# A change to a kernel

A Trainium2 kernel in Tile. Each change is traced through the code before it is run; then its result is given, and at the end why.

## The inputs

From the reference program:

~~~python
D_MODEL = 1024
BATCH = 1
SEQ = 256
DEPTH = 1
D_MIX = D_MODEL
ATT_WIDTH = D_MIX // 2
RET_WIDTH = D_MIX - ATT_WIDTH
ATT_HEADS = 8
ATT_KV_HEADS = 2
ATT_HEAD_DIM = ATT_WIDTH // ATT_HEADS
IDX_HEADS = 4
IDX_DIM = 64
TOPK_MAX = 256
Q_BLOCK = 128
RET_HEADS = 4
RET_HEAD_DIM = RET_WIDTH // RET_HEADS
RET_CHUNK = 128
ROPE_BASE = 10000.0
N_BUCKETS = 32
MAX_DISTANCE = 128
N_EXPERTS = 32
TOP_K = 4
D_FF = D_MODEL
SWIGLU_ALPHA = 1.702
SWIGLU_LIMIT = 7.0
MOE_BLOCK = 256
LN_EPS = 1e-5
DN_ALPHA = (2 * DEPTH) ** 0.25
DN_BETA = (8 * DEPTH) ** -0.25
IN_SPLITS = (ATT_WIDTH, ATT_KV_HEADS * ATT_HEAD_DIM, ATT_KV_HEADS * ATT_HEAD_DIM,
             IDX_HEADS * IDX_DIM, IDX_DIM, IDX_HEADS,
             RET_WIDTH, RET_WIDTH, RET_WIDTH, RET_WIDTH)
D_IN = sum(IN_SPLITS)
kernel_name = "dsa_retention_hybrid_moe_deepnorm"
_drawn_inputs = setup_inputs
def setup_inputs(seed: int = 0) -> dict:
    key = jax.random.key(seed)
    ks = jax.random.split(key, 20)
    f32 = jnp.float32
    D = D_MODEL
    nrm = lambda k, s: jax.random.normal(k, s, f32)
    col_scale = np.ones((D_IN,), np.float32)
    offs = np.concatenate([[0], np.cumsum(IN_SPLITS)])
    for j in (2, 8):
        col_scale[offs[j]:offs[j + 1]] = DN_BETA
    w_in = nrm(ks[3], (DEPTH, D, D_IN)) * D ** -0.5 * jnp.asarray(col_scale)
    return {
        "x": nrm(ks[0], (BATCH, SEQ, D)),
        "c": nrm(ks[1], (BATCH, D)),
        "rel_bias": nrm(ks[2], (N_BUCKETS, ATT_HEADS)) * 0.5,
        "w_ada": nrm(ks[4], (DEPTH, D, 6 * D)) * D ** -0.5 * 0.2,
        "b_ada": nrm(ks[5], (DEPTH, 6 * D)) * 0.01,
        "w_in": w_in,
        "ret_norm_g": 1.0 + 0.05 * nrm(ks[6], (DEPTH, RET_WIDTH)),
        "w_out": nrm(ks[7], (DEPTH, D_MIX, D)) * D_MIX ** -0.5 * DN_BETA,
        "ln1_g": 1.0 + 0.05 * nrm(ks[8], (DEPTH, D)),
        "ln1_b": 0.01 * nrm(ks[9], (DEPTH, D)),
        "w_router": nrm(ks[10], (DEPTH, D, N_EXPERTS)) * D ** -0.5,
        "b_router": 0.01 * nrm(ks[11], (DEPTH, N_EXPERTS)),
        "w_gate_up": nrm(ks[12], (DEPTH, N_EXPERTS, D, 2 * D_FF)) * D ** -0.5 * DN_BETA,
        "b_gate_up": 0.01 * nrm(ks[13], (DEPTH, N_EXPERTS, 2 * D_FF)),
        "w_down": nrm(ks[14], (DEPTH, N_EXPERTS, D_FF, D)) * D_FF ** -0.5 * DN_BETA,
        "b_down": 0.01 * nrm(ks[15], (DEPTH, N_EXPERTS, D)),
        "ln2_g": 1.0 + 0.05 * nrm(ks[16], (DEPTH, D)),
        "ln2_b": 0.01 * nrm(ks[17], (DEPTH, D)),
    }
def setup_inputs(seed=0):
    import zlib
    import numpy as np
    out = dict(_drawn_inputs(seed))
    spreads = {}
    factors = {'b_ada': 4.021,
     'ret_norm_g': 4.169,
     'ln1_b': 4.172,
     'b_router': 7.644,
     'b_gate_up': 25.749,
     'b_down': 8.0,
     'ln2_b': 5.761,
     'rel_bias': 2.757}
    for name, (base, spread) in spreads.items():
        noise = np.random.default_rng([zlib.crc32(name.encode()), seed]).standard_normal(out[name].shape)
        drawn = base * np.exp(spread * noise) if base else spread * noise
        out[name] = __import__('jax').numpy.asarray(drawn.astype(out[name].dtype))
    for name, factor in factors.items():
        out[name] = (out[name] * factor).astype(out[name].dtype)
    return out
~~~

## The kernel

This version passes the check below.

~~~python
import math
from contextlib import ExitStack
import numpy as np
import concourse.bass as bass
import concourse.tile as tile
from concourse import mybir
F32 = mybir.dt.float32
F32R = mybir.dt.float32r
I32 = mybir.dt.int32
AF = mybir.ActivationFunctionType
OP = mybir.AluOpType
AX = mybir.AxisListType
SEQ, D, H = 256, 1024, 8
E, FF, CAP = 32, 1024, 64
LIMIT = CAP
NEG, PICKED, PAD = -1.0e30, -3.0e38, 3.0e38
ALPHA = 2.0 ** 0.25
EPS = 1e-5
RING = 6
DBG = None
MODS = 2
SPLIT = 192
def constants():
    f = np.float32
    i = np.arange(128)
    ident = np.eye(128, dtype=f)
    flip = ident[::-1].copy()
    below = (i[:, None] < i[None, :]).astype(f)
    acausal = np.where(i[None, :] > i[:, None], f(NEG), f(0))
    inv = (f(1.0) / (f(10000.0) ** (np.arange(0, 128, 2, dtype=f) / f(128)))).astype(f)
    ang = (np.arange(SEQ, dtype=f)[:, None] * inv[None, :]).astype(f).T
    cos = np.concatenate([np.cos(ang), np.cos(ang)]).astype(f)
    sin = np.concatenate([np.sin(ang), -np.sin(ang)]).astype(f)
    cst = np.concatenate([ident, flip, below, acausal, cos, sin], 1)
    u = 255 - np.arange(384)
    n = np.maximum(u, 0)
    nf = np.maximum(n, 1).astype(f)
    large = 16 + (np.log(nf / f(16)) / f(math.log(8.0)) * f(16)).astype(np.int32)
    bucket = np.where(n < 16, n, np.minimum(large, 31))
    hot = np.zeros((33, 384), f)
    hot[bucket, np.arange(384)] = 1
    hot[:, u < 0] = 0
    hot[32, u < 0] = 1
    lg = np.log(1.0 - 2.0 ** (-5.0 - np.arange(4)))
    dec = np.zeros((1, 4 * 384))
    for h in range(4):
        dec[0, h * 384:h * 384 + 256] = np.exp(lg[h] * np.arange(256)) * 128 ** -0.5
        dec[0, h * 384 + 256:(h + 1) * 384] = np.exp(-lg[h] * i)
    return {"cst": cst.astype(f), "hot": hot, "dec": dec.astype(f)}
def layer(ctx, tc, t, out):
    nc = tc.nc
    V, A, G, T = nc.vector, nc.scalar, nc.gpsimd, nc.tensor
    keep = ctx.enter_context(tc.tile_pool(name="keep", bufs=1))
    ring = ctx.enter_context(tc.tile_pool(name="ring", bufs=RING))
    psum = ctx.enter_context(tc.tile_pool(name="psum", bufs=2, space=bass.MemoryType.PSUM))
    dram = ctx.enter_context(tc.tile_pool(name="dram", bufs=1, space=bass.MemoryType.DRAM))
    pre = ExitStack()
    wk = pre.enter_context(tc.tile_pool(name="wk", bufs=1))
    def dbg(name, ap):
        if DBG is not None and name in DBG:
            nc.gpsimd.dma_start(out=DBG[name], in_=ap)
    def ps(tag, shape=(128, 512), name=None):
        return psum.tile(list(shape), F32, name=name or "ps_" + tag, tag=tag, bufs=4 if tag == "g" else 2)
    def mm(o, l, r, start=True, stop=True):
        T.matmul(o, l, r, start=start, stop=stop)
    def sb(name, *shape, pool=None, dt=F32, bufs=1, tag=None):
        return (pool or wk).tile(list(shape), dt, name=name, tag=tag or name, bufs=bufs)
    load = nc.sync.dma_start
    small = A.dma_start
    def spare(name, i, dt=F32):
        return ring.tile([128, 2048], dt, name=name, tag=f"x{i}", bufs=1)
    def rtile():
        return ring.tile([128, 2048], F32, name="w", tag="w", bufs=RING)
    scr7 = spare("scr7", 7).rearrange("p (i c) -> p i c", i=4)
    scr8, scr9, scr10 = spare("scr8", 8), spare("scr9", 9), spare("scr10", 10)
    scr6 = spare("scr6", 6)
    ident = sb("ident", 128, 128, pool=keep)
    small(out=ident, in_=t["cst"][:, 0:128])
    c8 = sb("c8", 8, 128)
    small(out=c8, in_=t["c"].rearrange("o (k p) -> (o k) p", p=128))
    rel = sb("rel", 33, H)
    V.memset(rel[32:33], NEG)
    small(out=rel[0:32], in_=t["rel_bias"])
    hot = scr7[0:33, 0, 0:384]
    small(out=hot, in_=t["hot"])
    ones = sb("ones", 128, 128, pool=keep)
    G.memset(ones, 1.0)
    slots = sb("slots", 128, CAP, pool=keep)
    G.iota(slots, pattern=[[1, CAP]], base=1, channel_multiplier=0, allow_small_or_imprecise_dtypes=True)
    if LIMIT < CAP:
        G.memset(slots[:, LIMIT:], -1.0)
    epsc = sb("epsc", 128, 1, pool=keep)
    G.memset(epsc, EPS)
    sg = sb("sg", 8, 128)
    A.activation(sg, c8, AF.Silu)
    pc = ps("t")
    T.transpose(pc[:, 0:8], sg, ident[0:8, 0:8])
    cT = sb("cT", 128, 8, 32)
    V.tensor_copy(cT, pc[:, 0:8, None].to_broadcast([128, 8, 32]))
    mods, b_ada = {}, {}
    def mod_bias(part):
        b_ada[part] = sb("b_ada", 128, 512)
        G.memset(b_ada[part], 0.0)
        small(out=b_ada[part][0:128:32], in_=t["b_ada"][0, part * 2048:(part + 1) * 2048].rearrange("(a b) -> a b", b=512))
    def mod_step(part, k):
        if k == 0:
            mods[part] = ps("s", name="pm")
        pm = mods[part]
        w = rtile()
        load(out=w, in_=t["w_ada"][0, k * 128:(k + 1) * 128, part * 2048:(part + 1) * 2048])
        for j in range(4):
            mm(pm[32 * j:32 * j + 32], cT[:, k], w[:, j * 512:(j + 1) * 512], k == 0, k == 7)
    def mod_row(part):
        row = sb("modrow", 128, 512, pool=keep)
        V.tensor_add(row, mods[part], b_ada[part])
        return row
    def mod_cols(row, lo, n):
        pt = ps("t", (128, 4, 128), name="pmt")
        for b in range(4):
            T.transpose(pt[:, b], row[:, b * 128:(b + 1) * 128], ident)
        col = sb(f"mc{lo}{n}", 128, n, 4, bufs=2)
        V.tensor_copy(col, pt.rearrange("p b (j q) -> p j b q", q=32)[:, lo:lo + n, :, 0])
        return col
    def bcast_row(dst, row, j, add):
        pb = ps("t", name="pb")
        mm(pb, ident[:, 32 * j:32 * j + 1].to_broadcast([128, 128]), row)
        V.tensor_scalar(dst, pb, add, None, op0=OP.add)
    mod_bias(0)
    pf = ps("t")
    mm(pf[0:8, 0:384], rel, hot)
    f8 = scr7[0:8, 1, 0:384]
    V.tensor_copy(f8, pf[0:8, 0:384])
    fd = dram.tile([8, 384], F32, name="fd")
    nc.gpsimd.dma_start(out=fd, in_=f8)
    hank = sb("hank", 128, H, 256, tag="k8a")
    fap = fd[:]
    nc.gpsimd.dma_start(out=hank, in_=bass.AP(tensor=fap.tensor, offset=fap.offset, ap=[[1, 128], [384, H], [1, 256]]))
    dec = scr9[0:1, 0:1536]
    small(out=dec, in_=t["dec"])
    decay = scr8[:, 0:1024].rearrange("p (h c) -> p h c", h=4)
    for h in range(4):
        pd = ps("t", name="pd")
        mm(pd[:, 0:256], dec[:, h * 384 + 256:(h + 1) * 384], dec[:, h * 384:h * 384 + 256])
        A.activation(decay[:, h], pd[:, 0:256], AF.Copy)
    G.affine_select(decay[:, :, 0:128], decay[:, :, 0:128], pattern=[[0, 4], [1, 128]], base=0,
                    channel_multiplier=-1, compare_op=OP.is_ge, fill=0.0)
    ret_g = scr7[0:1, 2]
    small(out=ret_g, in_=t["ret_norm_g"])
    retg = scr9[:, 1536:2048]
    pb = ps("t")
    mm(pb, ones[0:1, :], ret_g)
    A.activation(retg, pb, AF.Copy)
    ln8 = sb("ln8", 16, 128)
    small(out=ln8[0:8], in_=t["ln1_g"].rearrange("o (k p) -> (o k) p", p=128))
    small(out=ln8[8:16], in_=t["ln1_b"].rearrange("o (k p) -> (o k) p", p=128))
    lnc = sb("lnc", 128, 16)
    pb = ps("t")
    T.transpose(pb[:, 0:16], ln8, ident[0:16, 0:16])
    A.activation(lnc, pb[:, 0:16], AF.Copy)
    cst = sb("cst", 128, 896)
    small(out=cst, in_=t["cst"][:, 128:1024])
    flip, below, acausal = cst[:, 0:128], cst[:, 128:256], cst[:, 256:384]
    cos, sin = cst[:, 384:640], cst[:, 640:896]
    xn = []
    for k in range(8):
        mod_step(0, k)
        if k in (3, 4):
            xs = sb(f"x{k - 3}", 128, D)
            load(out=xs, in_=t["x"][0, (k - 3) * 128:(k - 2) * 128, :])
            xn.append(xs)
    xT = []
    for b in range(8):
        if b % 2 == 0:
            xT.append(ps("g", (128, 2, 256), name="xT"))
        for s in range(2):
            T.transpose(xT[b // 2][:, b % 2, s * 128:(s + 1) * 128], xn[s][:, b * 128:(b + 1) * 128], ident)
    bias = sb("bias", 128, H, 256, pool=keep, tag="nn")
    for h in range(0, H, 2):
        pb = ps("t", (128, 2, 256), name="pbias")
        mm(pb, flip, hank[:, h:h + 2])
        A.activation(bias[:, h:h + 2], pb, AF.Copy)
    row = mod_row(0)
    ca = mod_cols(row, 0, 4)
    sha = ca[:, 0:2].rearrange("p a b -> p (a b)")
    sc1 = sb("sc1", 128, 8)
    V.tensor_scalar(sc1, ca[:, 2:4].rearrange("p a b -> p (a b)"), 1.0, None, op0=OP.add)
    hh = spare("hh", 0, F32R).rearrange("p (k t) -> p k t", k=8)
    hl = spare("hl", 1, F32R).rearrange("p (k t) -> p k t", k=8)
    for b in range(8):
        src = xT[b // 2][:, b % 2]
        if b % 2 == 0:
            f2 = sb("hfull", 128, 2, 256, bufs=2, tag="zT")
        f = f2[:, b % 2]
        A.activation(f, src, AF.Identity, bias=sha[:, b:b + 1], scale=sc1[:, b:b + 1])
        V.tensor_copy(hh[:, b], f)
        V.tensor_sub(hl[:, b], f, hh[:, b].bitcast(F32))
    queue = [(p, k) for p in (1, 2) for k in range(8)]
    def mod_next(n=1):
        for p, k in queue[:n]:
            mod_step(p, k)
        del queue[:n]
    nsplit = [0]
    def split(w, views):
        i = nsplit[0]
        nsplit[0] += 1
        hi = spare("whi", 2 + 2 * (i % 2), F32R)
        lo = spare("wlo", 3 + 2 * (i % 2), F32R)
        for src, dst in views:
            A.activation(dst(hi), src, AF.Copy)
            (G if i % 4 == 3 and i < 13 else V).tensor_tensor(dst(lo), src, dst(hi).bitcast(F32), op=OP.subtract)
        return hi, lo
    def w_in(c0, n):
        w = rtile()
        wv = w[:, 0:8 * n].rearrange("p (k c) -> p k c", k=8)
        load(out=wv, in_=t["w_in"][0, :, c0:c0 + n].rearrange("(k p) c -> p k c", p=128))
        hi, lo = split(w, [(w[:, 0:8 * n], lambda d: d[:, 0:8 * n])])
        return [d[:, 0:8 * n].rearrange("p (k c) -> p k c", k=8) for d in (hi, lo)]
    def w_in_q(r):
        w = rtile()
        wv = w.rearrange("p (k g c) -> p k g c", k=8, g=2)
        for g in range(2):
            load(out=wv[:, :, g], in_=t["w_in"][0, :, 256 * g + 64 * r:256 * g + 64 * r + 128]
                 .rearrange("(k p) c -> p k c", p=128))
        hi, lo = split(w, [(wv[:, :, :, 64 * b:64 * b + 64],
                            lambda d, b=b: d.rearrange("p (b k g c) -> p b k g c", b=2, k=8, g=2)[:, b])
                           for b in range(2)])
        return [d.rearrange("p (b k c) -> p b k c", b=2, k=8) for d in (hi, lo)]
    def proj_t(po, w, c0, m):
        hi, lo = w
        for k in range(8):
            mm(po, hi[:, k, c0:c0 + m], hh[:, k], k == 0, False)
            mm(po, hi[:, k, c0:c0 + m], hl[:, k], False, False)
        for k in range(8):
            mm(po, lo[:, k, c0:c0 + m], hh[:, k], False, k == 7)
    def proj_n(po, w, s):
        hi, lo = w
        ss = slice(s * 128, (s + 1) * 128)
        for k in range(8):
            mm(po, hh[:, k, ss], hi[:, k], k == 0, False)
            mm(po, hl[:, k, ss], hi[:, k], False, False)
        for k in range(8):
            mm(po, hh[:, k, ss], lo[:, k], False, k == 7)
    w = w_in(1024, 68)
    pk = ps("g")
    proj_t(pk[0:68, 0:256], w, 0, 68)
    w = w_in(768, 256)
    idx = scr6[:, 0:1024].rearrange("p (i c) -> p i c", i=4)
    kiT = idx[:, 2]
    V.tensor_copy(kiT[0:64], pk[0:64, 0:256])
    V.tensor_copy(kiT[64:128], pk[0:64, 0:256])
    wiT = idx[0:4, 3]
    A.activation(wiT, pk[64:68, 0:256], AF.Copy)
    pq = ps("g", (128, 2, 256), name="pq")
    for b in range(2):
        proj_t(pq[:, b], w, b * 128, 128)
    qiT = idx[:, 0:2]
    A.activation(qiT, pq, AF.Copy)
    pw = ps("t")
    for s in range(2):
        T.transpose(pw[:, 4 * s:4 * s + 4], wiT[:, s * 128:(s + 1) * 128], ident[0:4, 0:4])
    wi = sb("wi", 128, 8)
    V.tensor_scalar(wi, pw[:, 0:8], 0.0625, None, op0=OP.mult)
    score = []
    for s in range(2):
        n = 128 * (s + 1)
        rel_s = []
        for half in range(2):
            p_ = ps("g", (128, 2, 256), name="psc")
            for b in range(2):
                mm(p_[:, b, 0:n], qiT[half * 64:half * 64 + 64, b, s * 128:(s + 1) * 128],
                   kiT[half * 64:half * 64 + 64, 0:n])
            r = scr7[:, 2 * s + half].rearrange("p (b c) -> p b c", b=2)
            A.activation(r[:, :, 0:n], p_[:, :, 0:n], AF.Relu)
            rel_s.append(r)
        sc = sb(f"score{s}", 128, n)
        if s:
            G.memset(sc[:, 0:128], 0.0)
        G.tensor_copy(sc[:, n - 128:n], acausal)
        for h in range(4):
            V.scalar_tensor_tensor(sc, rel_s[h % 2][:, h // 2, 0:n], wi[:, 4 * s + h:4 * s + h + 1], sc,
                                   op0=OP.mult, op1=OP.add)
        score.append(sc)
        for r in range(8):
            best = sb("best", 128, 8, bufs=2)
            V.max(best, sc)
            V.match_replace(sc, best, sc, PICKED)
        V.tensor_scalar(sc, sc, PICKED, NEG, op0=OP.not_equal, op1=OP.mult)
    qaT = sb("qaT", 128, 4, 256, tag="k4a")
    for r in range(0, 4, 2):
        hi, lo = w_in_q(r)
        pq = ps("g", (128, 2, 256), name="pq")
        for b in range(2):
            proj_t(pq[:, b], (hi[:, b], lo[:, b]), 0, 128)
        A.activation(qaT[:, r:r + 2], pq, AF.Copy)
    mod_next()
    w = w_in(512, 256)
    pk = ps("g", (128, 2, 256), name="pk")
    for b in range(2):
        proj_t(pk[:, b], w, 128 * b, 128)
    kva = scr8[:, 1024:1536].rearrange("p (b c) -> p b c", b=2)
    A.activation(kva, pk, AF.Copy)
    kaT = kva[:, 0]
    pv = ps("t", name="pv")
    for s in range(2):
        T.transpose(pv[:, s * 128:(s + 1) * 128], kva[:, 1, s * 128:(s + 1) * 128], ident)
    va = sb("va", 128, 2, 128)
    A.activation(va, pv[:, 0:256].rearrange("p (s c) -> p s c", s=2), AF.Copy)
    rot = sb("rot", 128, 2, 4, 256, tag="k8c")
    def rotary(dst, c0, m):
        for b2 in range(2):
            mod_next(MODS)
            w = w_in(c0 + 256 * b2, 256)
            pr = ps("g", (128, 2, 256), name="pr")
            for b in range(2):
                proj_t(pr[:, b], w, b * 128, 128)
            a = scr8[:, 1536:2048].rearrange("p (b c) -> p b c", b=2)
            V.tensor_mul(a, pr, cos[:, None, :].to_broadcast([128, 2, 256]))
            o = dst[:, 2 * b2:2 * b2 + 2]
            V.tensor_mul(o[0:64], pr[64:128], sin[64:128, None, :].to_broadcast([64, 2, 256]))
            V.tensor_mul(o[64:128], pr[0:64], sin[0:64, None, :].to_broadcast([64, 2, 256]))
            G.tensor_add(o, o, a)
        return dst
    pt_ = [m[:, 0:1536].rearrange("p (r c) -> p r c", r=4) for m in (scr9, scr10)]
    def softmax(s, r):
        n = 128 * (s + 1)
        for g in range(2):
            hs = slice(64 * g, 64 * g + 64)
            h = 4 * g + r
            bm = scr7[:, g].rearrange("p (b c) -> p b c", b=2)
            G.tensor_add(bm[:, :, 0:n], bias[:, h:h + 2, 256 - n:256], score[s][:, None, :].to_broadcast([128, 2, n]))
            pl = ps("g", (128, 2, 256), name="pl")
            for b in range(2):
                mm(pl[:, b, 0:n], qaT[hs, r + b, s * 128:(s + 1) * 128], kaT[hs, 0:n])
            lg = scr7[:, 2 + g].rearrange("p (b c) -> p b c", b=2)
            V.scalar_tensor_tensor(lg[:, :, 0:n], pl[:, :, 0:n], 0.125, bm[:, :, 0:n], op0=OP.mult, op1=OP.add)
            mx = sb("mx", 128, 2, bufs=2)
            V.tensor_reduce(mx, lg[:, :, 0:n], axis=AX.X, op=OP.max, negate=True)
            sm = sb("sm", 128, 2, bufs=2)
            for b in range(2):
                A.activation(lg[:, b, 0:n], lg[:, b, 0:n], AF.Exp, bias=mx[:, b:b + 1], scale=1.0,
                             accum_out=sm[:, b:b + 1])
            V.reciprocal(sm, sm)
            for b in range(2):
                V.tensor_scalar(lg[:, b, 0:n], lg[:, b, 0:n], sm[:, b:b + 1], None, op0=OP.mult)
            pp = ps("t", (128, 2, 256), name="pp")
            for b in range(2):
                for k in range(s + 1):
                    T.transpose(pp[:, b, k * 128:(k + 1) * 128], lg[:, b, k * 128:(k + 1) * 128], ident)
            c0 = 0 if s == 0 else 128
            A.activation(pt_[g][:, r:r + 2, c0:c0 + n], pp[:, :, 0:n], AF.Copy)
    qrT = rotary(rot[:, 0], 1092, 0)
    softmax(0, 0)
    softmax(0, 2)
    krT = rotary(rot[:, 1], 1604, 2)
    softmax(1, 0)
    softmax(1, 2)
    vr = scr6[:, 0:1024].rearrange("p (s c) -> p s c", s=2)
    gr = scr6[:, 1024:2048].rearrange("p (s c) -> p s c", s=2)
    for b in range(2):
        mod_next(MODS)
        w = w_in(2116 + 256 * b, 256)
        pv = ps("g", (128, 2, 256), name="pv")
        for s in range(2):
            proj_n(pv[:, s], w, s)
        A.activation(vr[:, :, 256 * b:256 * b + 256], pv, AF.Copy)
    for b in range(2):
        mod_next(MODS)
        w = w_in(2628 + 256 * b, 256)
        pv = ps("g", (128, 2, 256), name="pv")
        for s in range(2):
            proj_n(pv[:, s], w, s)
        A.activation(gr[:, :, 256 * b:256 * b + 256], pv, AF.Silu)
    for s in range(2):
        G.tensor_mul(gr[:, s], gr[:, s], retg)
    ch = sb("ch", 128, 8, 256, tag="k8a", dt=F32R)
    pos = []
    for r in range(0, 4, 2):
        po = ps("g", (128, 2, 256), name="po")
        for b in range(2):
            for g in range(2):
                o = po[64 * g:64 * g + 64, b]
                mm(o, va[:, 0, 64 * g:64 * g + 64], pt_[g][:, r + b, 0:256], True, False)
                mm(o[:, 128:256], va[:, 1, 64 * g:64 * g + 64], pt_[g][:, r + b, 256:384], False, True)
        pos.append(po)
    at = scr9[:, 0:1536].rearrange("p (h c) -> p h c", h=4)
    for h in range(0, 4, 2):
        pa = ps("g", (128, 2, 256), name="pa")
        for b in range(2):
            mm(pa[:, b], krT[:, h + b, 0:128], qrT[:, h + b])
        V.tensor_mul(at[:, h:h + 2, 0:256], pa, decay[:, h:h + 2])
    pa = ps("g", (128, 4, 128), name="pa")
    for h in range(4):
        mm(pa[:, h], krT[:, h, 128:256], qrT[:, h, 128:256])
    V.tensor_mul(at[:, :, 256:384], pa, decay[:, :, 0:128])
    cl = sb("cl", 128, 8, 256, dt=F32R, tag="k8c")
    def cat(k, src):
        A.activation(ch[:, k:k + 2], src, AF.Copy)
        V.tensor_sub(cl[:, k:k + 2], src, ch[:, k:k + 2].bitcast(F32))
    for i in range(2):
        cat(2 * i, pos[i])
    rn = scr10[:, 0:1024].rearrange("p (s c) -> p s c", s=2)
    for s in range(2):
        po = ps("g", (128, 4, 128), name="po")
        for h in range(4):
            mm(po[:, h], at[:, h, s * 128:(s + 1) * 128], vr[:, 0, h * 128:(h + 1) * 128], True, s == 0)
            if s:
                mm(po[:, h], at[:, h, 256:384], vr[:, 1, h * 128:(h + 1) * 128], False, True)
        st = sb("st", 128, 4, 6, bufs=2)
        mv = sb("mv", 128, 4, 2, bufs=2)
        for h in range(4):
            V.bn_stats(st[:, h], po[:, h])
            V.bn_aggr(mv[:, h], st[:, h])
        sd = sb("sd", 128, 4, bufs=2)
        A.activation(sd, mv[:, :, 1], AF.Sqrt, bias=epsc)
        V.reciprocal(sd, sd)
        for h in range(4):
            V.tensor_scalar(rn[:, s, h * 128:(h + 1) * 128], po[:, h], mv[:, h, 0:1], sd[:, h:h + 1],
                            op0=OP.subtract, op1=OP.mult)
        V.tensor_mul(rn[:, s], rn[:, s], gr[:, s])
    nn = sb("nn", 128, 2, D, pool=keep, tag="nn")
    mod_bias(1)
    rowb = mod_row(1)
    mod_bias(2)
    cb = mod_cols(rowb, 2, 2)
    ga = sb("ga", 128, D, tag="k4a")
    for j in range(2):
        bcast_row(ga[:, j * 512:(j + 1) * 512], rowb, j, 1.0)
    mod_next(16)
    w_rt = sb("w_rt", 128, 8, E)
    small(out=w_rt, in_=t["w_router"][0].rearrange("(k p) e -> p k e", p=128))
    b_rt = sb("b_rt", 1, E)
    small(out=b_rt, in_=t["b_router"])
    wo = []
    for r in range(0, 4, 2):
        w = rtile()
        wv = w.rearrange("p (b c) -> p b c", b=2)
        for g in range(2):
            load(out=wv[64 * g:64 * g + 64],
                 in_=t["w_out"][0, 256 * g + 64 * r:256 * g + 64 * (r + 2), :].rearrange("(b p) c -> p b c", p=64))
        wo.append(w)
    for h in range(0, 4, 2):
        w = rtile()
        load(out=w.rearrange("p (b c) -> p b c", b=2), in_=t["w_out"][0, 512 + 128 * h:512 + 128 * (h + 2), :]
             .rearrange("(b p) c -> p b c", p=128))
        wo.append(w)
    b_gu = sb("b_gu", 128, 512, pool=keep)
    small(out=b_gu, in_=t["b_gate_up"][0].rearrange("e (a b) -> (e a) b", b=512))
    rows_ = sb("rows_", 128, 512, pool=keep)
    b_dn = rows_[0:64]
    small(out=b_dn, in_=t["b_down"][0].rearrange("e (a b) -> (e a) b", b=512))
    for i, n in enumerate(("ln1_g", "ln1_b", "ln2_g", "ln2_b")):
        small(out=rows_[64 + 2 * i:66 + 2 * i], in_=t[n].rearrange("o (a b) -> (o a) b", b=512))
    rowc = mod_row(2)
    cc = mod_cols(rowc, 0, 2)
    ha = sb("ha", 128, 8, pool=keep)
    hb = sb("hb", 128, 8, pool=keep)
    tmp8 = sb("tmp8", 128, 8)
    V.tensor_scalar(tmp8, cc.rearrange("p a b -> p (a b)"), 1.0, None, op0=OP.add)
    V.tensor_mul(ha, tmp8, lnc[:, 0:8])
    V.tensor_mul(hb, tmp8, lnc[:, 8:16])
    V.tensor_add(hb, hb, cb.rearrange("p a b -> p (a b)"))
    w_ha = sb("w_ha", 128, 8, E)
    V.tensor_tensor(w_ha, w_rt, ha[:, :, None].to_broadcast([128, 8, E]), op=OP.mult)
    def out_proj(ks, s, j):
        ss, js = slice(s * 128, (s + 1) * 128), slice(j * 512, (j + 1) * 512)
        for k in ks:
            hi, lo = [d.rearrange("p (b c) -> p b c", b=2)[:, k % 2, js] for d in wos[k // 2]]
            mm(pz[s][j], ch[:, k, ss], hi, k == 0, False)
            mm(pz[s][j], cl[:, k, ss], hi, False, False)
            mm(pz[s][j], ch[:, k, ss], lo, False, k == 7)
    def out_all(k2):
        for s in range(2):
            for j in range(2):
                out_proj((2 * k2, 2 * k2 + 1), s, j)
    def split_wo(k2):
        wos.append(split(wo[k2], [(wo[k2], lambda d: d)]))
    pz = [[ps("g", name="pz") for _ in range(2)] for _ in range(2)]
    wos = []
    split_wo(0)
    split_wo(1)
    out_all(0)
    for h in (0, 2):
        pp = ps("t", (128, 2, 256), name="pp")
        for b in range(2):
            for s in range(2):
                T.transpose(pp[:, b, s * 128:(s + 1) * 128], rn[:, s, (h + b) * 128:(h + b + 1) * 128], ident)
        cat(4 + h, pp)
    split_wo(2)
    out_all(1)
    split_wo(3)
    out_all(2)
    part = sb("part", 128, 2, E)
    V.tensor_reduce(part[:, 0], w_ha.rearrange("p k e -> p e k"), axis=AX.X, op=OP.add)
    w_hb = sb("w_hb", 128, 8, E)
    V.tensor_tensor(w_hb, w_rt, hb[:, :, None].to_broadcast([128, 8, E]), op=OP.mult)
    V.tensor_reduce(part[:, 1], w_hb.rearrange("p k e -> p e k"), axis=AX.X, op=OP.add)
    pw = ps("s", (128, 2, 256), name="pw")
    mm(pw[:, 0, 0:E], ones, part[:, 0])
    mm(pw[:, 1, 0:E], ones, part[:, 1], True, False)
    mm(pw[:, 1, 0:E], ones[0:1, :], b_rt, False, True)
    sums = sb("sums", 128, 2, E)
    A.activation(sums, pw[:, :, 0:E], AF.Copy)
    lgt = sb("lgt", 128, 2, 36, pool=keep)
    G.memset(lgt[:, :, 0:4], PAD)
    top = sb("top", 128, 2, 8, pool=keep)
    rest = sb("rest", 128, 2, 36, pool=keep)
    msk = sb("msk", 128, 2, E, pool=keep)
    for s in range(2):
        st = sb("lst", 128, 2, 6, bufs=2)
        pr = ps("s")
        z = nn[:, s]
        for j in range(2):
            js = slice(j * 512, (j + 1) * 512)
            out_proj((6, 7), s, j)
            V.tensor_mul(z[:, js], pz[s][j], ga[:, js])
            V.scalar_tensor_tensor(z[:, js], xn[s][:, js], ALPHA, z[:, js], op0=OP.mult, op1=OP.add)
            pn = ps("t", (128, 4, 128), name="pn")
            for b in range(4):
                T.transpose(pn[:, b], z[:, j * 512 + b * 128:j * 512 + (b + 1) * 128], ident)
            zT = sb("zT", 128, 4, 128, bufs=2)
            A.activation(zT, pn, AF.Copy)
            V.bn_stats(st[:, j], z[:, js])
            for b in range(4):
                k = 4 * j + b
                mm(pr[:, 0:E], zT[:, b], w_ha[:, k], k == 0, k == 7)
        mv = sb("lmv", 128, 2, bufs=2)
        V.bn_aggr(mv, st)
        sd = sb("lsd", 128, 2, bufs=2)
        A.activation(sd[:, 0:1], mv[:, 1:2], AF.Sqrt, bias=epsc)
        V.reciprocal(sd[:, 0:1], sd[:, 0:1])
        V.tensor_scalar(sd[:, 1:2], mv[:, 0:1], -1.0, None, op0=OP.mult)
        lraw = sb("lraw", 128, E, bufs=2)
        V.scalar_tensor_tensor(lraw, sums[:, 0], sd[:, 1:2], pr[:, 0:E], op0=OP.mult, op1=OP.add)
        V.scalar_tensor_tensor(lgt[:, s, 4:36], lraw, sd[:, 0:1], sums[:, 1], op0=OP.mult, op1=OP.add)
        V.max(top[:, s], lgt[:, s])
        V.match_replace(rest[:, s], top[:, s], lgt[:, s], PICKED)
        V.tensor_scalar(msk[:, s], rest[:, s, 4:36], PICKED, None, op0=OP.is_equal)
        V.tensor_mul(sd[:, 1:2], sd[:, 0:1], sd[:, 1:2])
        A.activation(z, z, AF.Identity, bias=sd[:, 1:2], scale=sd[:, 0:1])
    dbg("nn", nn)
    prk = ps("s", (128, 2, 256), name="prk")
    mm(prk[:, 0, 0:E], below, msk[:, 0])
    mm(prk[:, 1, 0:E], ones, msk[:, 0], True, False)
    mm(prk[:, 1, 0:E], below, msk[:, 1], False, True)
    rk = sb("rk", 128, 2, E, pool=keep)
    V.scalar_tensor_tensor(rk, prk[:, :, 0:E], 1.0, msk, op0=OP.add, op1=OP.mult)
    gate = sb("gate", 128, 2, E, pool=keep)
    def finish_routing():
        nv0 = sb("nv0", 128, 2, pool=keep)
        den = sb("den", 128, 2, pool=keep)
        V.tensor_scalar(nv0, top[:, :, 4], -1.0, None, op0=OP.mult)
        for s in range(2):
            A.activation(gate[:, s], lgt[:, s, 4:36], AF.Exp, bias=nv0[:, s:s + 1], scale=1.0)
            V.scalar_tensor_tensor(gate[:, s], gate[:, s], 1.0, msk[:, s], op0=OP.mult, op1=OP.mult,
                                   accum_out=den[:, s:s + 1])
        V.reciprocal(den, den)
        for s in range(2):
            V.tensor_scalar(gate[:, s], gate[:, s], den[:, s:s + 1], None, op0=OP.mult)
        V.scalar_tensor_tensor(late, rk, float(LIMIT) + 0.5, gate, op0=OP.is_gt, op1=OP.mult)
        nc.gpsimd.dma_start(out=late_d.rearrange("(s p) e -> p s e", p=128), in_=late)
        most = sb("most", 128, 1, pool=keep)
        V.tensor_reduce(most, rk, axis=AX.XY, op=OP.max)
        pm = ps("s")
        T.transpose(pm[0:1, 0:128], most, ident)
        V.tensor_reduce(most[0:1], pm[0:1, 0:128], axis=AX.X, op=OP.max)
        V.tensor_scalar(over, most[0:1], float(LIMIT) + 0.5, None, op0=OP.is_gt)
    late = sb("late", 128, 2, E, pool=keep)
    late_d = dram.tile([256, E], F32, name="late_d")
    over = sb("over", 1, 1, pool=keep, dt=I32)
    gf = sb("gf", 128, D, pool=keep)
    pre.close()
    mk = ctx.enter_context(tc.tile_pool(name="mk", bufs=2))
    acc = mk.tile([128, 2, D], F32, name="acc", bufs=1)
    def rows(i, scale):
        r = mk.tile([128, D], F32, name="lnrow", tag="y", bufs=3)
        for j in range(2):
            pb = ps("s", name="pb")
            mm(pb, ident[64:72, 64 + 2 * i + j:65 + 2 * i + j].to_broadcast([8, 128]), rows_[64:72])
            A.activation(r[:, j * 512:(j + 1) * 512], pb, AF.Copy, scale=scale)
        return r
    def residual():
        g, b = rows(0, ALPHA), rows(1, ALPHA)
        for s in range(2):
            G.tensor_mul(acc[:, s], nn[:, s], g)
            G.tensor_add(acc[:, s], acc[:, s], b)
    nslot = [0]
    def slot():
        i = nslot[0] % (RING + 11)
        nslot[0] += 1
        return rtile() if i < RING else spare("w", (0, 1, 8, 7, 9, 6, 10, 2, 3, 4, 5)[i - RING])
    def load_up(e):
        ws = []
        for k in range(8):
            w = slot()
            load(out=w, in_=t["w_gate_up"][0, e, k * 128:(k + 1) * 128, :])
            ws.append(w)
        return ws
    def load_down(e):
        ws = []
        for i in range(4):
            w = slot().rearrange("p (j c) -> p j c", j=2)
            load(out=w, in_=down_rows(e, i))
            ws.append(w)
        return ws
    def load_down_last(e):
        ws = [slot().rearrange("p (j c) -> p j c", j=2) for _ in range(4)]
        for c in range(2):
            cs = slice(c * 512, (c + 1) * 512)
            for i in range(4):
                for js in ((slice(0, 1), slice(1, 2)) if c == 1 and i == 3 else (slice(0, 2),)):
                    load(out=ws[i][:, js, cs], in_=down_rows(e, i)[:, js, cs])
        return ws
    def down_rows(e, i):
        return t["w_down"][0, e, i * 256:(i + 1) * 256, :].rearrange("(p j) c -> p j c", j=2)
    def dispatch(pair):
        e = 2 * pair
        oh = mk.tile([128, 2, 2, CAP], F32, name="oh")
        for s in range(2):
            V.tensor_tensor(oh[:, s], slots[:, None, :].to_broadcast([128, 2, CAP]),
                            rk[:, s, e:e + 2, None].to_broadcast([128, 2, CAP]), op=OP.is_equal)
        xe = mk.tile([128, 8, 128], F32, name="xe")
        for b4 in range(0, 8, 4):
            pg = ps("t", (128, 4, 128), name="pg")
            for b in range(4):
                i = b4 + b
                for s in range(2):
                    mm(pg[:, b], nn[:, s, i * 128:(i + 1) * 128], oh[:, s].rearrange("p e c -> p (e c)"),
                       s == 0, s == 1)
            for b in range(4):
                i = b4 + b
                if b % 2 == 0:
                    V.tensor_scalar(xe[:, i], pg[:, b], ha[:, i:i + 1], hb[:, i:i + 1], op0=OP.mult, op1=OP.add)
                else:
                    A.activation(xe[:, i], pg[:, b], AF.Identity, bias=hb[:, i:i + 1], scale=ha[:, i:i + 1])
        return xe, oh
    def weigh(pair, oh):
        e = 2 * pair
        for s in range(2):
            V.tensor_tensor(oh[:, s], oh[:, s], gate[:, s, e:e + 2, None].to_broadcast([128, 2, CAP]), op=OP.mult)
        po = ps("t", name="pohT")
        for s in range(2):
            T.transpose(po[:, s * 128:(s + 1) * 128], oh[:, s].rearrange("p e c -> p (e c)"), ident)
        ohT = mk.tile([128, 256], F32, name="ohT")
        A.activation(ohT, po[:, 0:256], AF.Copy)
        return ohT
    def swiglu(act, pg, pu):
        g = mk.tile([128, 512], F32, name="sw_g")
        s = mk.tile([128, 512], F32, name="sw_s", bufs=1)
        u = mk.tile([128, 512], F32, name="sw_u")
        V.tensor_scalar(g, pg, 7.0, None, op0=OP.min)
        A.activation(s, g, AF.Sigmoid, scale=1.702)
        V.tensor_scalar(u, pu, 7.0, -7.0, op0=OP.min, op1=OP.max)
        V.tensor_mul(g, g, s)
        V.scalar_tensor_tensor(act, u, 1.0, g, op0=OP.add, op1=OP.mult)
    def up(e, xe, ws):
        pg, pu = ps("g", name="pgate"), ps("g", name="pup")
        x0 = (e % 2) * CAP
        for k in range(8):
            w = ws[k]
            for q, p_ in ((0, pg), (2, pu)):
                for c in range(2):
                    mm(p_[64 * c:64 * c + 64], xe[:, k, x0:x0 + CAP], w[:, (q + c) * 512:(q + c + 1) * 512],
                       k == 0, False)
        for q, p_ in ((0, pg), (2, pu)):
            for c in range(2):
                r = 4 * e + q + c
                mm(p_[64 * c:64 * c + 64], ident[:, r:r + 1].to_broadcast([128, CAP]), b_gu, False, True)
        act = mk.tile([128, 512], F32, name="act")
        swiglu(act, pg, pu)
        return act
    def act_t(act, aT):
        pa = ps("t", (128, 4, 128), name="pact")
        for i in range(2):
            for j in range(2):
                T.transpose(pa[:, 2 * i + j], act[:, 256 * i + j:256 * i + j + 255:2], ident)
        A.activation(aT, pa, AF.Copy)
        return aT
    def down_bias(py, e):
        for c in range(2):
            r = 2 * e + c
            mm(py[64 * c:64 * c + 64], ident[0:64, r:r + 1].to_broadcast([64, CAP]), b_dn, True, False)
    def down_part(py, aT, w, i):
        for j in range(2):
            a = aT[:, 2 * (i % 2) + j, 64 * (i // 2):64 * (i // 2) + 64]
            for c in range(2):
                mm(py[64 * c:64 * c + 64], a, w[:, j, c * 512:(c + 1) * 512], False, i == 3 and j == 1)
    def down_out(py, e, y):
        o = (e % 2) * CAP
        for c in range(2):
            V.tensor_mul(y[o:o + CAP, c], py[64 * c:64 * c + 64], gf[64 * c:64 * c + 64, c * 512:(c + 1) * 512])
    def down(e, act, y, ws):
        aT = act_t(act, mk.tile([128, 4, 128], F32, name="aT"))
        py = ps("s", name="py")
        down_bias(py, e)
        for i in range(4):
            down_part(py, aT, ws[i], i)
        down_out(py, e, y)
    def scatter(y, ohT):
        for s in range(2):
            for c in range(2):
                p_ = ps("s", name="psc")
                mm(p_, ohT[:, s * 128:(s + 1) * 128], y[:, c])
                o = acc[:, s, c * 512:(c + 1) * 512]
                V.tensor_add(o, o, p_)
    def otile():
        nslot[0] += 1
        return spare("w", (6, 10, 2, 3, 4, 5)[nslot[0] % 6])
    def overflow():
        with tc.For_i(0, E) as e:
            bgd = rows_[96:102]
            nc.sync.dma_start(out=bgd[0:4], in_=t["b_gate_up"][0, bass.ds(e, 1), :].rearrange("e (a b) -> (e a) b", b=512))
            nc.sync.dma_start(out=bgd[4:6], in_=t["b_down"][0, bass.ds(e, 1), :].rearrange("e (a b) -> (e a) b", b=512))
            gc = mk.tile([128, 2], F32, name="ov_gc", bufs=1)
            nc.sync.dma_start(out=gc, in_=late_d.rearrange("(s p) e -> p s e", p=128)[:, :, bass.ds(e, 1)]
                              .rearrange("p s e -> p (s e)"))
            for s in range(2):
                h2T = mk.tile([128, 8, 128], F32, name="xe")
                for b4 in range(0, 8, 4):
                    pn = ps("t", (128, 4, 128), name="pn")
                    for b in range(4):
                        i = b4 + b
                        T.transpose(pn[:, b], nn[:, s, i * 128:(i + 1) * 128], ident)
                        V.tensor_scalar(h2T[:, i], pn[:, b], ha[:, i:i + 1], hb[:, i:i + 1], op0=OP.mult, op1=OP.add)
                p4 = [ps("g", name="ov_p") for _ in range(4)]
                for k in range(8):
                    w = otile()
                    nc.sync.dma_start(out=w, in_=t["w_gate_up"][0, bass.ds(e, 1), k * 128:(k + 1) * 128, :]
                                      .rearrange("e p c -> p (e c)"))
                    for q in range(4):
                        mm(p4[q], h2T[:, k], w[:, q * 512:(q + 1) * 512], k == 0, False)
                for q in range(4):
                    mm(p4[q], ident[96:102, 96 + q:97 + q].to_broadcast([6, 128]), bgd, False, True)
                aTs = []
                for c in range(2):
                    act = mk.tile([128, 512], F32, name="act")
                    swiglu(act, p4[c], p4[2 + c])
                    aTs.append(act_t(act, mk.tile([128, 4, 128], F32, name="aT")))
                py = [ps("s", name="py") for _ in range(2)]
                for i in range(4):
                    w = otile().rearrange("p (j c) -> p j c", j=2)
                    nc.sync.dma_start(out=w, in_=t["w_down"][0, bass.ds(e, 1), i * 256:(i + 1) * 256, :]
                                      .rearrange("e (p j) c -> p (e j) c", j=2))
                    for j in range(2):
                        for c in range(2):
                            mm(py[c], aTs[i // 2][:, 2 * (i % 2) + j], w[:, j, c * 512:(c + 1) * 512],
                               i == 0 and j == 0, False)
                for c in range(2):
                    mm(py[c], ident[96:102, 100 + c:101 + c].to_broadcast([6, 128]), bgd, False, True)
                    tm = mk.tile([128, 512], F32, name="sw_g")
                    V.tensor_mul(tm, py[c], gf[:, c * 512:(c + 1) * 512])
                    o = acc[:, s, c * 512:(c + 1) * 512]
                    V.scalar_tensor_tensor(o, tm, gc[:, s:s + 1], o, op0=OP.mult, op1=OP.add)
    xe, oh = dispatch(0)
    for j in range(2):
        bcast_row(gf[:, j * 512:(j + 1) * 512], rowc, 2 + j, 1.0)
    finish_routing()
    ohT = weigh(0, oh)
    acts, ys = {}, {}
    for e in range(E - 1):
        wu = load_up(e)
        wd = load_down(e - 1) if e else None
        if e % 2 == 0:
            y = mk.tile([128, 2, 512], F32, name="y", bufs=3)
        acts[e] = up(e, xe, wu), y, ohT
        if e == 0:
            residual()
        if e % 2 == 1:
            xe, oh = dispatch(e // 2 + 1)
            ohT = weigh(e // 2 + 1, oh)
        if e:
            a, yp, op = acts.pop(e - 1)
            down(e - 1, a, yp, wd)
            if e % 2 == 0:
                scatter(yp, op)
    wu = load_up(E - 1)
    wd = load_down(E - 2)
    wl = load_down_last(E - 1)
    g2, b2 = rows(2, 1.0), rows(3, 1.0)
    a, y, ohT = acts.pop(E - 2)
    aT = spare("aT", 9).rearrange("p (e i c) -> p e i c", e=4, i=4)
    act_t(a, aT[:, 0])
    act_t(up(E - 1, xe, wu), aT[:, 1])
    r = nc.values_load(over[0:1, 0:1], min_val=0, max_val=1)
    with tc.If(r > 0):
        overflow()
    ctx.enter_context(tc.manual_schedule())
    st = [mk.tile([128, 2, 6], F32, name="fst") for _ in range(2)]
    mv = mk.tile([128, 2, 2], F32, name="fmv")
    sd = mk.tile([128, 2, 2], F32, name="fsd")
    qs = [slice(64 * q, 64 * q + 64) for q in range(2)]
    halves = [slice(0, 512), slice(512, 1024)]
    p1 = [[ps("g", name="p1") for _ in range(2)] for _ in range(2)]
    def quarter(c, q):
        return slice(c * 512 + q * 256, c * 512 + q * 256 + 256)
    def last_bias(c):
        py = ps("s", name="py")
        row = 2 * (E - 1) + c
        for q in range(2):
            mm(py[qs[q], 0:256], ident[0:64, row:row + 1].to_broadcast([64, CAP]), b_dn[:, quarter(0, q)], True, False)
        return py
    def last_part(c, i):
        for j in range(2):
            for q in range(2):
                mm(pl[c][qs[q], 0:256], aT[:, 1, 2 * (i % 2) + j, 64 * (i // 2):64 * (i // 2) + 64],
                   wl[i][:, j, quarter(c, q)], False, i == 3 and j == 1)
    def last_out(c):
        for q in range(2):
            V.tensor_mul(y[CAP:, c, quarter(0, q)], pl[c][qs[q], 0:256], gf[qs[q], quarter(c, q)])
    def x1_acc(s, c):
        mm(p1[s][c], ident, acc[:, s, halves[c]], True, False)
    def x1_scatter(s, c):
        mm(p1[s][c], ohT[:, s * 128:(s + 1) * 128], y[:, c], False, True)
        V.bn_stats(st[s][:, c], p1[s][c])
    def norm(s, c, lo=0, hi=512):
        o, cs = acc[:, s, c * 512 + lo:c * 512 + hi], slice(c * 512 + lo, c * 512 + hi)
        V.scalar_tensor_tensor(o, p1[s][c][:, lo:hi], mv[:, s, 0:1], g2[:, cs], op0=OP.subtract, op1=OP.mult)
        V.scalar_tensor_tensor(o, o, sd[:, s, 0:1], b2[:, cs], op0=OP.mult, op1=OP.add)
    def norm_pool(s, c, lo=0, hi=512):
        o, cs = acc[:, s, c * 512 + lo:c * 512 + hi], slice(c * 512 + lo, c * 512 + hi)
        A.activation(o, p1[s][c][:, lo:hi], AF.Identity, bias=sd[:, s, 1:2], scale=sd[:, s, 0:1])
        G.tensor_mul(o, o, g2[:, cs])
        G.tensor_add(o, o, b2[:, cs])
    def spread(s):
        V.reciprocal(sd[:, s, 0:1], sd[:, s, 0:1])
        V.scalar_tensor_tensor(sd[:, s, 1:2], mv[:, s, 0:1], -1.0, sd[:, s, 0:1], op0=OP.mult, op1=OP.mult)
    def store(s, c, queue):
        queue.dma_start(out=out[0, s * 128:(s + 1) * 128, halves[c]], in_=acc[:, s, halves[c]])
    py = ps("s", name="py")
    down_bias(py, E - 2)
    for i in range(4):
        down_part(py, aT[:, 0], wd[i], i)
        x1_acc(i // 2, i % 2)
    down_out(py, E - 2, y)
    pl = [last_bias(c) for c in range(2)]
    for i in range(4):
        last_part(0, i)
    last_out(0)
    last_part(1, 0)
    for s in range(2):
        x1_scatter(s, 0)
        last_part(1, 1 + s)
    last_part(1, 3)
    last_out(1)
    x1_scatter(0, 1)
    V.bn_aggr(mv[:, 0], st[0])
    A.activation(sd[:, 0, 0:1], mv[:, 0, 1:2], AF.Sqrt, bias=epsc)
    x1_scatter(1, 1)
    spread(0)
    norm_pool(0, 0)
    V.bn_aggr(mv[:, 1], st[1])
    A.activation(sd[:, 1, 0:1], mv[:, 1, 1:2], AF.Sqrt, bias=epsc)
    norm(0, 1)
    store(0, 1, nc.sync)
    spread(1)
    norm_pool(1, 0, 0, SPLIT)
    norm(1, 0, SPLIT)
    norm(1, 1)
    store(0, 0, nc.scalar)
    store(1, 0, nc.scalar)
    store(1, 1, nc.sync)
_INS = ["x", "c", "rel_bias", "w_ada", "b_ada", "w_in", "ret_norm_g", "w_out", "ln1_g", "ln1_b", "w_router",
        "b_router", "w_gate_up", "b_gate_up", "w_down", "b_down", "ln2_g", "ln2_b"]
def kernel(**inputs):
    import concourse.bacc as bacc
    from concourse.bass_utils import run_bass_kernel_spmd
    nc = bacc.Bacc("TRN2", target_bir_lowering=False, num_devices=1)
    arrays = {f"in_{n}": np.ascontiguousarray(inputs[n]) for n in _INS}
    arrays.update({f"in_{n}": a for n, a in constants().items()})
    aps = {n[3:]: nc.dram_tensor(n, a.shape, mybir.dt.from_np(a.dtype), kind="ExternalInput").ap()
           for n, a in arrays.items()}
    out = nc.dram_tensor("out_0", (1, SEQ, D), F32, kind="ExternalOutput").ap()
    with tile.TileContext(nc) as tc:
        with ExitStack() as ctx:
            layer(ctx, tc, aps, out)
    r = run_bass_kernel_spmd(nc, [arrays], core_ids=[0])
    return r.results[0]["out_0"]
~~~

## The check

Each version is built for the chip and then run in the instruction-level simulator with its race detector on. The run must end, and the outputs must be finite and agree with the reference within bounds. A version can fail by a data race, a semaphore race, a deadlock, NaN or inf, wrong values, a read of memory that it has not written, or a refusal by the build. The simulator fills memory that was never written with NaN and refuses most reads of bytes that still belong to an earlier tile. Tile gives a tile its slot at its first write; tiles of one tag take their slots in the order in which the code first writes them, while other ready work may be reordered; a deadlock over slots is found when the kernel is built. The race detector takes semaphore waits and drains, with what follows from them, as order. Queue order serves between TensorE's matmuls and transposes, except in the row-tile case below; on another engine it does not order a compute instruction's write after an earlier compute instruction's read, whatever the distance. It also counts as data races, when nothing orders them, two engines on one PSUM bank and 32-partition quadrant, reads included; two matmuls from different row tiles of one tiling mode into one bank and quadrant; and two Pool instructions in which different Q7 cores both read or both write the same 16 partitions, the cores being counted from each operand's start partition. A wait on an engine's compute instruction covers its earlier compute instructions. Most reads of SBUF or PSUM bytes last written under another tensor's name are refused, padding included.

## Change 1, to the kernel above

~~~diff
--- before.py
+++ after.py
@@ -704,7 +704,7 @@
                 V.tensor_add(o, o, p_)
     def otile():
         nslot[0] += 1
-        return spare("w", (6, 10, 2, 3, 4, 5)[nslot[0] % 6])
+        return spare("w", (0, 1, 8, 7, 9)[nslot[0] % 5])
     def overflow():
         with tc.For_i(0, E) as e:
             bgd = rows_[96:102]
@@ -774,22 +774,17 @@
                 scatter(yp, op)
     wu = load_up(E - 1)
     wd = load_down(E - 2)
-    wl = load_down_last(E - 1)
-    g2, b2 = rows(2, 1.0), rows(3, 1.0)
-    a, y, ohT = acts.pop(E - 2)
-    aT = spare("aT", 9).rearrange("p (e i c) -> p e i c", e=4, i=4)
-    act_t(a, aT[:, 0])
-    act_t(up(E - 1, xe, wu), aT[:, 1])
     r = nc.values_load(over[0:1, 0:1], min_val=0, max_val=1)
+    n = nslot[0]
     with tc.If(r > 0):
         overflow()
+    nslot[0] = n
     ctx.enter_context(tc.manual_schedule())
     st = [mk.tile([128, 2, 6], F32, name="fst") for _ in range(2)]
     mv = mk.tile([128, 2, 2], F32, name="fmv")
     sd = mk.tile([128, 2, 2], F32, name="fsd")
     qs = [slice(64 * q, 64 * q + 64) for q in range(2)]
     halves = [slice(0, 512), slice(512, 1024)]
-    p1 = [[ps("g", name="p1") for _ in range(2)] for _ in range(2)]
     def quarter(c, q):
         return slice(c * 512 + q * 256, c * 512 + q * 256 + 256)
     def last_bias(c):
@@ -825,15 +820,28 @@
         V.scalar_tensor_tensor(sd[:, s, 1:2], mv[:, s, 0:1], -1.0, sd[:, s, 0:1], op0=OP.mult, op1=OP.mult)
     def store(s, c, queue):
         queue.dma_start(out=out[0, s * 128:(s + 1) * 128, halves[c]], in_=acc[:, s, halves[c]])
+    wl = load_down_last(E - 1)
+    act, y, ohT = acts.pop(E - 2)
+    aT = spare("aT", 9).rearrange("p (e i c) -> p e i c", e=4, i=4)
+    act_t(act, aT[:, 0])
+    g2, b2 = rows(2, 1.0), rows(3, 1.0)
+    act = up(E - 1, xe, wu)
+    p1 = [[ps("g", name="p1") for _ in range(2)] for _ in range(2)]
     py = ps("s", name="py")
     down_bias(py, E - 2)
     for i in range(4):
         down_part(py, aT[:, 0], wd[i], i)
-        x1_acc(i // 2, i % 2)
+        if i == 0:
+            act_t(act, aT[:, 1])
+        else:
+            x1_acc(*((0, 1), (1, 1), (1, 0))[i - 1])
     down_out(py, E - 2, y)
-    pl = [last_bias(c) for c in range(2)]
+    pl = [last_bias(0)]
     for i in range(4):
         last_part(0, i)
+        if i == 2:
+            x1_acc(0, 0)
+            pl.append(last_bias(1))
     last_out(0)
     last_part(1, 0)
     for s in range(2):
~~~

### Trace

1. The hunks in order.
   - `otile`: tags change from x6, x10, x2..x5 modulo 6 to x0, x1, x8, x7, x9 modulo 5.
   - The block with `load_down_last`, `rows(2..3)`, both `act_t` calls and `up(E - 1)` leaves its place ahead of the `tc.If`. `n = nslot[0]` and its restore bracket the If. `p1` leaves its old place.
   - The moved block returns after `manual_schedule`. The second `act_t` goes into the `down_part` loop. `x1_acc` runs as (0,1), (1,1), (1,0), then (0,0). `last_bias(1)` runs after `last_part(0, 2)`.

2. Ring slots, counted. `load_up(0)` takes 0..7, and e=1..30 take 12 each, so 368 are used before `load_up(31)`.
   - 368 mod 17 = 11, so its eight tiles are x6, x10, x2, x3, x4, x5, w, w.
   - `load_down(30)` is 376..379, indices 2..5, all w.
   - Would `otile` overwrite live weights? `wu` and `wd` are now live across the If, in x6, x10, x2..x5 and the six w slots. The new `otile` tags share none of these.

3. Who last held x0, x1, x8, x7, x9? These are counts 363..367. Count 363 is `load_up(30)` with k=7, and 364..367 are `load_down(29)`. `up(30)` and `down(29, ...)` both stand in loop trip e=30, ahead of the If. Their readers all precede it, so the five slots can be released with nothing from after the If.

4. The counter. Tracing `overflow()` adds 24 to `nslot[0]` (8+4, twice). Without the restore the next index would be 404 mod 17 = 13, which is x2, a live `wu` tile. `nslot[0] = n` brings back 380 mod 17 = 6, so `wl` gets x0, x1, x8, x7, and `aT` takes x9. None coincides with `wu` or `wd`. These are first written after the If, so a one-buffer tag passes from the last overflow tile to `wl`.

5. Tiles now live across the If in tags that overflow uses too.
   - `xe` (bufs=2): pair 15, written at e=29, is read by `up(31)` after the If. Overflow creates `h2T` under the same tag for s=0 and s=1. Does s=1 need pair 15's slot? One slot is free, that of pair 14, whose last reader is `up(29)`. `h2T` s=0 takes it. Its readers are the 64 matmuls of p4 in each trip (8 k × 4 q is 32 for one s).
   - Correction to that count: 32 matmuls for one s read one `h2T`. They need only otiles and g banks, so the slot comes free and s=1 follows in it.
   - This relies on slots coming from whichever is free, not by strict rotation. The printed lines do not show the allocator.

6. `act` (bufs=2): act(30) is now read after the If by `act_t(act, aT[:, 0])`. act(29) went in `down(29)`. Inside overflow, `swiglu` for c=0 writes the free slot, and `act_t` reads it before c=1 is written, so one slot suffices. Both overflow `aT` tiles are live together, but act 30 no longer needs an `aT` of mk and `down(29)` has finished with its own: two slots, two tiles. `sw_g`, `sw_s` and `sw_u` hold nothing across the If.

7. PSUM in overflow. Four `ov_p` tiles need all four g banks. `up(30)`'s pg and pu are read by its `swiglu` before the If, and `p1` is not yet written. Two `py` tiles need both s banks, and `scatter(yp, op)` at e=30 has its reads in the adds before. t tiles are short-lived, and s=1's `pn` comes after s=0's `pact` in code order. No tile from outside is held.

8. Does overflow touch bytes that the moved code reads later? It writes `rows_[96:102]` and `acc`. `rows()` reads `rows_[64:72]`, and `b_dn` is `rows_[0:64]`. `acc` is first read by `x1_acc`, which follows the If as before.

9. The tail's y tag (bufs=3). g2, b2 and y(15) are first written in that order: `rows` writes g2 and b2, then `down_out(py, E - 2, y)` writes y[0:64]. y(14) was last read in `scatter` at e=30. Three slots serve three tiles, and `last_out` writes `y[CAP:]` before `x1_scatter` reads that half column.

10. g banks in the tail. `pgate` and `pup` of expert 31 take two. `x1_acc(0,1)` and `(1,1)` can take the other two; `(1,0)` and `(0,0)` need pg and pu back. Those are read by `swiglu` within `up(31)`, which precedes `act_t(act, aT[:, 1])` at i=0, itself ahead of every `x1_acc`. TensorE therefore does not wait on anything behind it. Each of the four p1 pairs appears exactly once: i=1,2,3 give three, and `if i == 2: x1_acc(0, 0)` in the next loop the fourth, before `x1_scatter(0, 0)`.

11. s banks in the tail. `rows` uses four short `pb` tiles, each read by ScalarE. Then py and pl[0] fill both banks. `last_bias(1)` needs py back, and its only reader, `down_out`, is written before `pl = [last_bias(0)]`. VectorE needs for it only `down_part` results already issued. `last_part(1, 0)` comes after the append, so `pl[1]` exists.

12. Row tiles. `rows` multiplies with K=8 at partition 64, then py's bias uses K=64 at partition 0, possibly in the same bank. Between them stands the ScalarE read of `pb`, on whose completion the new tile's write depends. `last_bias(1)` sits between two `last_part(0, ..)` calls but goes to another bank. By the Trainium skill's PSUM page a starting matmul clears bits only in its own bank and written quadrants, so pl[0]'s sums keep their bits.

13. `aT`: column 0 is written before `down_part(py, aT[:, 0], ...)` and column 1 at i=0, before `last_part(0, 0)`. Later ScalarE writes fall in column 1 only. `wl` is loaded by DMA in the named tiles; i=3 with c=1 is split into two loads that together cover both j.

14. Python names. `n` and `act` become locals of `layer`; each nested function that uses these names takes or assigns its own. `ohT`, `y` and `g2` are bound before the closures run. `xe` is still pair 15, since overflow names its tile `h2T` locally. Every operand keeps its earlier form, and no buffer grows.

15. Weighing. No fault was met. The riskiest access is overflow's second `h2T` in the `xe` tag while pair 15 stays live. It closes on `mm(p4[q], h2T[:, k], ...)`, the last use of the first `h2T`, provided a freed slot is reused whichever it is. Strict rotation would make a deadlock at the build. The next risk, a clash of `otile` with live weights, closes on the new tag tuple and `nslot[0] = n`. The forecast is a pass.

Verdict before the run: it passes the check (chance of passing: 84 in 100).

### Result

The version deadlocked.

~~~text
DeadlockException: Deadlock detected!
Tile xe_5636 (needed by I-5619, BassTileConditionalBlock from kernel.py::779) is waiting for a slot of tag 'xe' (without tag= or offset=, a tile's tag is its name) of pool 'mk' (bufs=2); only 1 of that tag's slots is held (by xe_5407), but this control-flow block can't start until as many are free as its body uses.
If the tiles on a line above must be live at the same time, raise bufs= for their tag or give some of them another tag.
  line 880, in kernel: with tile.TileContext(nc) as tc:
~~~

## Trying a fix

The message says that the block needs 'xe' tile xe_5636, likely an `h2T`, and cannot start until as many 'xe' slots (bufs=2) are free as its body uses; xe_5407 holds one. That is pair 15: the change moved `up(E - 1, xe, wu)` behind the If. Overflow names two `h2T` tiles `xe`, so it likely asks for both slots at entry, and step 5's release inside the body comes too late. `act` has the same slip: act(30) waits for the moved `act_t`, while each s makes two. The repair takes both tags out of the body. More buffers cost 6 KiB; the pools already sum to about 207 of 208 KiB. Slot x9 is dead there: its 2048 columns hold `h2T` (1024) and two acts (512 each), with `otile` keeping four tags.

~~~diff
--- before.py
+++ after.py
@@ -705,5 +705,5 @@
     def otile():
         nslot[0] += 1
-        return spare("w", (0, 1, 8, 7, 9)[nslot[0] % 5])
+        return spare("w", (0, 1, 8, 7)[nslot[0] % 4])
     def overflow():
         with tc.For_i(0, E) as e:
@@ -715,5 +715,6 @@
                               .rearrange("p s e -> p (s e)"))
             for s in range(2):
-                h2T = mk.tile([128, 8, 128], F32, name="xe")
+                ov = spare("ov", 9)
+                h2T = ov[:, 0:1024].rearrange("p (k c) -> p k c", k=8)
                 for b4 in range(0, 8, 4):
                     pn = ps("t", (128, 4, 128), name="pn")
@@ -733,5 +734,5 @@
                 aTs = []
                 for c in range(2):
-                    act = mk.tile([128, 512], F32, name="act")
+                    act = ov[:, 1024 + 512 * c:1536 + 512 * c]
                     swiglu(act, p4[c], p4[2 + c])
                     aTs.append(act_t(act, mk.tile([128, 4, 128], F32, name="aT")))
~~~

The body no longer asks for `xe` or `act`, so pair 15 and act(30) may stay live. Its x9 needs one slot, whose last holder was read in `down(29, ...)`; the tile of s=1 waits only for the matmuls and transposes of s=0. `aT` takes x9 after the If. No space is added. Tags g, s, t, `aT` and `sw_*` have no holder across the If. The remaining risk is a second fault in the reordered tail, never reached so far. A pass is likely. Chance of passing: 82 in 100.

The patched version passed the check.

The pass confirms that the block can start once `xe` and `act` are out of its body; the patched version was not run on a chip. That `act` alone would have stopped the build stays unproven, since both hunks ran together. The patch cures the fault for the check and keeps the whole reordering. It gives up the fifth `otile` tag and the overlap of s=1's `h2T` with s=0's work.

## Why change 1 failed

It fits the conditional being scheduled as one unit. A holder that leaves too few slots free and whose last reader stands behind the block therefore makes a cycle if that reader also waits for the block, as here.

Before the change `act_t(up(E - 1, xe, wu), aT[:, 1])` and `act_t(a, aT[:, 0])` stood ahead of `with tc.If(r > 0):`, so both tags were released first.

On a chip. The build stops while the instructions are being ordered, so no program exists and nothing reaches a chip.

The trace in hindsight. Step 5 reached the right tag and closed it wrongly: "`h2T` s=0 takes it", with s=1 to follow in the same slot. It assumed that tiles inside the block obtain slots one at a time, as outside. The question was not free choice against rotation, as steps 5 and 15 put it, but what the block as a unit needs before it starts.

Step 6 reasons in the same way with "so one slot suffices" for `act`. Step 5's 64 matmuls was rightly corrected to 32.

Recounted, the ring numbers hold: 368 mod 17 = 11, 376 gives 2, 380 gives 6, and 404 gives 13 (x2). Count 363 is x0 and 367 is x9. The ring slots were sound; the tag `xe` of pool `mk` was not. Step 14 is wrong on one point, without effect: `n` was already a local of `layer`, bound by its loop `for i, n in enumerate(...)`.

To carry over. When the last reader of a tile is moved behind a `tc.If`, add the slots still held in each tag by tiles that the block's body does not use to the slots that the body uses in that tag, and compare the sum with bufs. Count the body's tiles in that tag, but at most bufs: the repair's two `ov` tiles share the one slot of x9, and it passed. Within that limit, possible reuse inside the body did not lower what the block needed before it started.
